# A change to a kernel

A Trainium2 kernel in raw Bass. Each change is traced through the code before it is run; then its result is given, and at the end why.

## The inputs

From the reference program:

~~~python
D_MODEL = 2048
BATCH = 1
SEQ = 256
DEPTH = 1
CONV_DIM = D_MODEL
CONV_WIDTH = 3
GDN_K_HEADS = 16
GDN_V_HEADS = 32
GDN_K_DIM = D_MODEL // GDN_K_HEADS
GDN_V_DIM = D_MODEL // GDN_V_HEADS
GDN_QK_WIDTH = GDN_K_HEADS * GDN_K_DIM
GDN_V_WIDTH = GDN_V_HEADS * GDN_V_DIM
GDN_CONV_WIDTH = 4
GDN_CHUNK = 64
FOX_HEADS = 16
FOX_DIM = D_MODEL // FOX_HEADS
FOX_WIDTH = FOX_HEADS * FOX_DIM
Q_BLOCK = 128
D_FF = 4 * D_MODEL
LN_EPS = 1e-5
NORM_EPS = 1e-6
DEEPNORM_ALPHA = (2 * DEPTH) ** 0.25
DEEPNORM_BETA = (8 * DEPTH) ** -0.25
SPLIT_SIZES = (CONV_DIM, CONV_DIM, CONV_DIM,
               GDN_QK_WIDTH, GDN_QK_WIDTH, GDN_V_WIDTH, GDN_V_WIDTH,
               GDN_V_HEADS, GDN_V_HEADS,
               FOX_WIDTH, FOX_WIDTH, FOX_WIDTH, FOX_HEADS,
               D_MODEL, D_MODEL, D_MODEL)
IN_WIDTH = sum(SPLIT_SIZES)
kernel_name = 'hybrid_conv_gdn_fox_gated_merge_deepnorm_adaln'
~~~

The reference program's inputs, by name, type and shape:

~~~text
x: float32 [1, 256, 2048]
c: float32 [1, 2048]
w_ada: float32 [1, 2048, 12288]
b_ada: float32 [1, 12288]
w_in: float32 [1, 2048, 26704]
conv_w: float32 [1, 3, 2048]
gdn_conv_w: float32 [1, 4, 6144]
gdn_a_log: float32 [1, 32]
gdn_dt_bias: float32 [1, 32]
gdn_norm_w: float32 [1, 64]
fox_f_bias: float32 [1, 16]
w_branch_a: float32 [1, 2048, 2048]
w_branch_b: float32 [1, 2048, 2048]
w_branch_c: float32 [1, 2048, 2048]
w_o: float32 [1, 2048, 2048]
ln1_g: float32 [1, 2048]
ln1_b: float32 [1, 2048]
w_ff1: float32 [1, 2048, 8192]
w_ff2: float32 [1, 8192, 2048]
ln2_g: float32 [1, 2048]
ln2_b: float32 [1, 2048]
~~~

## The kernel

This version passes the check below. Parts that the changes do not touch are left out, as marked.

~~~python
import concourse.bass as bass
from concourse import mybir
from contextlib import ExitStack
import math
F32 = mybir.dt.float32
F32R = mybir.dt.float32r
ALU = mybir.AluOpType
ACT = mybir.ActivationFunctionType
P = 128
S = 256
MT = S // P
D = 2048
KT = D // P
NC = 512
NCH = D // NC
BPC = NC // P
UK = 2
UPJ = KT // UK
RAWS = 4
PARTS = 4
LEAD = 3
U2 = 4
DFF = 4 * D
# ... lines 24 to 32 left out
TAPS_A, TAPS_G = 3, 4
LN_EPS, NORM_EPS = 1e-5, 1e-6
LOG_TERMS = 8
ALPHA = 2.0 ** 0.25
BIG = 1e30
NMOD = 6 * NCH
NMOD_FIRST = 2 * NCH
# ... lines 40 to 51 left out
MODS = 2
MMODS = NMOD - NMOD_FIRST - MODS * NCH
MAIN_RAW = MAIN_UNITS + MODS * UPJ
MOD_AFTER = (5, 7, 9, 11, 13, 15, 18, 21, 45, 47, 49, 51, 53, 55, 57, 60)
MERGES = 3 * NCH
MERGE_UNITS = MERGES * 2 * UPJ
# ... lines 58 to 60 left out
R_MERGE = R_MAIN + NCH * MAIN_RAW
R_OUT = R_MERGE + MERGE_UNITS + MMODS * UPJ
R_FF = R_OUT + NCH * UPJ
J_MERGE = NCH * len(MAIN_JOBS)
J_OUT = J_MERGE + 3 * NCH * 2
J_FF = J_OUT + NCH
FFQ = DFF // D
FF_JOBS = 2 * NCH
# ... lines 69 to 71 left out
AT_W, AT_D = (86, 91), (88, 93)
AT_Y, AT_Z, AT_X, AT_O = (95, 102), (96, 103), (98, 105), (99, 106)
AT_KS, AT_FK = 100, 108
# ... lines 75 to 80 stand in the diff
        g, half = divmod(n, 2)
        for m in range(UPJ):
            if half == 0 and g and m == UPJ // 2:
# ... lines 84 to 103 left out
def plain_place(u):
# ... lines 105 to 107 left out
        self.sem, self.per, self.made = sem, per, 0
    def value(self, i, k):
        return i * self.per + k
class Order:
    def __init__(self, eng, sem):
        self.eng, self.sem, self.base, self.i, self.pad, self.n, self.last = eng, sem, 0, 0, 0, 0, None
    def begin(self, i, pad):
        self.i, self.pad, self.n, self.last = i, pad, 0, None
    def do(self, ins, sig=None, k=None):
        if sig is None:
            self.n += 1
            ins.then_inc(self.sem, 1)
            self.last = (self.sem, self.i * self.pad + (self.base + self.n))
        else:
            sig.made += 1
            ins.then_inc(sig.sem, 1)
            self.last = (sig.sem, sig.value(self.i, k))
    def do_count(self, ins, sem, value):
        ins.then_inc(sem, 1)
        self.last = (sem, value)
    def after(self):
        if self.last is not None:
            self.eng.wait_ge(self.last[0], self.last[1])
            self.last = None
    def end(self, passes=1):
        assert self.n <= self.pad, (self.n, self.pad)
        self.after()
        if self.n:
            self.eng.wait_ge(self.sem, self.i * self.pad + (self.base + self.n))
        if self.pad > self.n:
            self.eng.sem_inc(self.sem, self.pad - self.n)
        self.base += passes * self.pad
        self.i = 0
def layer_program(nc, x, c, w_ada, b_ada, w_in, conv_w, gdn_conv_w, gdn_a_log, gdn_dt_bias,
# ... lines 142 to 144 left out
    with ctx:
# ... lines 146 to 157 left out
        w_hi = sb("w_hi", [P, PARTS, UK, NC], F32R)
        w_lo = sb("w_lo", [P, PARTS, UK, NC], F32R)
        u_hi = sb("u_hi", [P, KT, S], F32R)
        u_lo = sb("u_lo", [P, KT, S], F32R)
# ... lines 162 to 169 left out
        FQ = sb("FQ", [P, BPC, S])
        FK = sb("FK", [P, BPC, S])
# ... lines 172 to 174 left out
        TT = sb("TT", [P, KPC, QH, P])
# ... lines 176 to 184 left out
        VB = [VC[:, h, :].rearrange("p (t r c) -> p t r c", t=MT, r=2) for h in range(KPC)]
# ... lines 186 to 214 left out
        cur_cwa = sb("cur_cwa", [P, TAPS_A, BPC])
        eps_b = sb("eps_b", [P, 3])
# ... lines 217 to 239 left out
        z_hi = sb("z_hi", [P, KT, S], F32R, at=tmp_at)
        z_lo = sb("z_lo", [P, KT, S], F32R, at=tmp_at + 16384)
        merged = sb("merged", [P, MT, D], at=tmp_at + 32768)
        sig = sb("sig", [P, MT, NC], at=tmp_at + 49152)
        gated = sb("gated", [P, MT, NC], at=tmp_at + 53248)
        x1 = sb("x1", [P, MT, D], at=y_at)
        xr = sb("xr", [P, MT, D], at=y_at + 16384)
        gate_b = sb("gate_b", [P, D], at=y_at + 32768)
        u2_ring = sb("u2_ring", [P, U2, NC], at=y_at + 32768)
        ln_g = sb("ln_g", [P, D], at=y_at + 40960)
        ln_b = sb("ln_b", [P, D], at=tmp_at + 49152)
        gate2_b = sb("gate2_b", [P, D], at=tmp_at + 32768)
        ff_part = sb("ff_part", [P, MT, NC], at=tmp_at + 32768 + 8192)
        stats = sb("stats", [P, MT, NCH, 6], at=tmp_at + 57344)
        aggr = sb("aggr", [P, MT, 2], at=tmp_at + 57344 + 256)
        rstd = sb("rstd", [P, MT], at=tmp_at + 57344 + 288)
# ... lines 256 to 259 left out
        acc = [ctx.enter_context(nc.psum_tensor(f"acc{p}", [P, MT, NC], F32)) for p in range(2)]
        bank = [ctx.enter_context(nc.psum_tensor(f"bank{p}", [P, NC], F32)) for p in range(4)]
# ... lines 262 to 264 left out
        raw_free, hi_ready, lo_ready, units_used = (
            signal(n) for n in ("raw_free", "hi_ready", "lo_ready", "units_used"))
        acc_free = [signal(f"acc_free{p}") for p in range(2)]
        own = {n: ctx.enter_context(nc.semaphore(f"{n}_order")) for n in ("act", "dve", "pool")}
        met = {n: signal(f"{n}_met") for n in ("pe", "act", "dve", "pool")}
        c_in, x_in, p_in, g_in, ws_in, ln_in, stored, slots_granted, beta_out, beta_in, decay_out = (
            signal(n) for n in ("c_in", "x_in", "p_in", "g_in", "ws_in", "ln_in", "stored", "slots_granted",
# ... lines 272 to 275 left out
        N = {}
        for name, per in dict(
# ... lines 278 to 284 stand in the diff
                d_made=4, decay_made=4, kk_done=4, low_made=4, it_masked=4, tt_zero=1, yn_zero=1,
                inv_made=1, t_turned=2 * len(LEVELS), w_done=4 * len(LEVELS), w_made=4 * len(LEVELS),
                d_done=4 * len(LEVELS), tt_made=4 * len(LEVELS), vb_made=4,
                y_done=4 * MT, yn_made=4 * MT, z_done=4 * MT, r_made=4 * MT, x_done=4 * MT, vn_made=4 * MT,
                vs_made=4, s_made=4, ks_done=4, r1_made=4, qs_made=4, in_done=4 * MT, o0_made=4, o1_made=4,
# ... lines 290 to 296 stand in the diff
                macc_full=1, mcol_full=1, mod_full=1).items():
            N[name] = signal(name, per)
# ... lines 299 to 303 left out
        w_ff1_t = w_ff1[0].rearrange("(k p) n -> p k n", p=P)
# ... lines 305 to 323 left out
        def job_wait(eng, j):
            eng.wait_ge(units_used.sem, j * UPJ + (PARTS + UPJ))
        @block.sync
        def _(sp):
            def load(r, rl, src, k0, col):
                if not isinstance(col, int):
                    col = sp.snap(col)
                if not isinstance(k0, int):
                    k0 = sp.snap(k0)
                sp.wait_ge(raw_free.sem, r + 1)
                if isinstance(r, int) and RAWS <= r < len(FIRST) + RAWS:
                    kind, n, m = FIRST[r - RAWS]
                    if kind == "m":
                        sp.wait_ge(N["raw_summed"].sem, n * UPJ + m + 1)
                sp.sem_inc(slots_granted.sem, 1)
                sp.dma_start(raw[:, rl % RAWS, :, :], src[:, bass.ds(k0, UK), bass.ds(col, NC)]
                             ).then_inc(raw_ready[rl % RAWS].sem, 16)
# ... lines 341 to 379 left out
            with sp.Fori(0, NCH // 2) as i:
                for u in range(2 * UPJ):
                    load(i * (2 * UPJ) + (R_OUT + u), u, w_o_t, UK * (u % UPJ), i * (2 * NC) + u // UPJ * NC)
            with sp.Fori(0, FFQ) as q:
                for j in range(FF_JOBS):
                    for u in range(UPJ):
                        r = q * (FF_JOBS * UPJ) + (R_FF + j * UPJ + u)
                        if j < NCH:
# ... lines 388 to 395 stand in the diff
            sp.wait_ge(stored.sem, 16 * MT)
        @block.gpsimd
        def _(pool):
            o = Order(pool, own["pool"])
            g = nc.gpsimd
            o.begin(0, 60)
            o.do(g.memset(ident[:, :], 0.0))
# ... lines 403 to 463 left out
        def _(act):
            o = Order(act, own["act"])
            a = nc.scalar
            def activate(dst, src, func, name=None, k=None, **kw):
                o.do(a.activation(dst, src, func, **kw), N[name] if name else None, k)
            def hi_unit(n, u, r, rl):
                act.wait_ge(raw_ready[rl % RAWS].sem, r)
                act.wait_ge(units_used.sem, n + 1)
                a.activation(w_hi[:, u % PARTS, :, :], raw[:, rl % RAWS, :, :], ACT.Copy).then_inc(hi_ready.sem, 1)
            def slots(i, units, unit0, raws, raw0, place, count):
                def one():
                    s = count[0]
                    count[0] += 1
                    if s % 2 and s // 2 < units:
                        u = s // 2 + LEAD
                        rl = place(u)
                        hi_unit(i * units + (unit0 + u), u, i * (16 * raws // RAWS) + 16 * ((raw0 + rl) // RAWS + 1), rl)
                def go_on(times=1):
                    for _ in range(times):
                        one()
                return go_on
# ... lines 485 to 495 left out
            act.dma_start(rows[0:TAPS_A * KT, 3, :], conv_w[0].rearrange("w (r p) -> (w r) p", p=P)).then_inc(p_in.sem, 16)
            for at, n, src in ((0, VH, gdn_a_log), (VH, VH, gdn_dt_bias), (2 * VH, FH, fox_f_bias)):
                act.dma_start(gpar[:, at:at + n], src[0].partition_broadcast(P)).then_inc(g_in.sem, 16)
            act.dma_start(norm_w[:, :], gdn_norm_w[0].partition_broadcast(P)).then_inc(g_in.sem, 16)
# ... lines 500 to 524 left out
            for group in range(FIRST_GROUPS):
                act.wait_ge(N["mod_first"].sem, group + 1)
                for g in (2 * group, 2 * group + 1):
                    k = 2 * g
                    activate(uT[:, k, :], uT[:, k, :], ACT.Identity, "u_even", g + 1,
                             scale=mod[:, KT + k:KT + k + 1], bias=mod[:, k:k + 1])
# ... lines 531 to 541 left out
            for i in range(NCH):
# ... lines 543 to 550 left out
                def take_job(i, job, dst, func=ACT.Copy):
                    job_wait(act, i * len(MAIN_JOBS) + job)
                    o.do_count(a.activation(dst, acc[job % 2][:, :, :], func),
                               acc_free[job % 2].sem, i * (len(MAIN_JOBS) // 2) + (job // 2 + 2))
                def take_last(i):
                    act.wait_ge(N["c_turned"].sem, N["c_turned"].value(i, 2))
# ... lines 557 to 566 left out
                def load_decay():
                    for t in range(MT):
                        src = decay_d[t, i * VPC:(i + 1) * VPC, :].rearrange("(h r) c -> h (r c)", r=2)
                        act.dma_start(IT[:, :, 2 * t:2 * t + 2, :].rearrange("p h r c -> p h (r c)"),
                                      src.partition_broadcast(P)).then_inc(decay_in.sem, 16)
# ... lines 572 to 574 left out
                if i:
                    to(1)
                    take_last(i - 1)
                    act.wait_ge(N["c_turned"].sem, N["c_turned"].value(i - 1, 3))
# ... lines 579 to 594 left out
                if i == 0:
# ... lines 596 to 599 left out
                    act.wait_ge(N["beta_turned"].sem, 1)
                    activate(beta_T[0:VH, :, :], bank[0][0:VH, 0:MT * P].rearrange("p (m c) -> p m c", m=MT), ACT.Copy, scale=-1.0)
                    act.wait_ge(N["sums_done"].sem, 1)
# ... lines 603 to 611 left out
                    act.wait_ge(N["decay_left"].sem, 1)
# ... lines 613 to 729 left out
                for f in range(KPC):
                    for t in range(MT):
                        s_ = SC[:, f, t * P:(1 + 2 * t) * P]
                        activate(s_, s_, ACT.Copy, *(("prob_made", 1) if (f, t) == (KPC - 1, MT - 1) else ()),
                                 scale=fmax[:, 1, MT * f + t:MT * f + t + 1])
# ... lines 735 to 742 left out
                wait("c_turned", 1)
# ... lines 744 to 749 left out
                o.end(NCH if i == NCH - 1 else 0)
            o.begin(0, 4)
            take_last(NCH - 1)
            o.end()
            meet(act, "act", 1, o)
# ... lines 755 to 760 stand in the diff
                o.begin(0, 10)
                if b:
                    job_wait(act, J_MERGE + 2 * NCH * b - 1)
                hi_split(z_hi, yT[b], "y_hi", 4 * b + 1)
                o.end()
                o.begin(0, 10)
                for i in range(NCH):
                    g = b * NCH + i
                    while count[0] < g * 4 * UPJ + KT + 1:
                        next_slot()
                    j = J_MERGE + 2 * g
# ... lines 772 to 813 stand in the diff
                next_slot = slots(i, FF_JOBS * UPJ, J_FF * UPJ, FF_JOBS * UPJ, R_FF, plain_place, count)
                if i == 0:
                    for g in range(KT // 2):
# ... lines 817 to 819 left out
                            act.wait_ge(N["u2_lo"].sem, g - U2 + 1)
                        activate(u2(g, 0), bank[k % 4][:, 0:S], ACT.Identity, "u2_even", g + 1,
# ... lines 822 to 827 stand in the diff
                    o.end()
                    o.begin(0, 60)
                for j in range(NCH):
                    while count[0] < (j + 1) * KT:
                        next_slot()
                    job_wait(act, i * FF_JOBS + (J_FF + j))
                    if j:
                        act.wait_ge(N["h_turned"].sem, N["h_turned"].value(i, j))
                    o.do_count(a.activation(stage[:, :, :], acc[j % 2][:, :, :], ACT.Relu),
                               acc_free[j % 2].sem, i * (FF_JOBS // 2) + ((J_FF + j) // 2 + 2))
# ... lines 838 to 840 left out
                    act.wait_ge(N["h_turned"].sem, N["h_turned"].value(i, j + 1))
                    for h in range(2):
# ... lines 843 to 856 stand in the diff
            o = Order(dve, own["dve"])
            v = nc.vector
            def tt(dst, in0, in1, op, name=None, k=None):
                o.do(v.tensor_tensor(dst, in0, in1, op), N[name] if name else None, k)
            def ts(dst, in0, s1, s2, op0, op1=ALU.bypass, name=None, k=None):
                o.do(v.tensor_scalar(dst, in0, s1, s2, op0, op1), N[name] if name else None, k)
            def stt(dst, in0, scalar, in1, op0, op1, name=None, k=None):
                o.do(v.scalar_tensor_tensor(dst, in0, scalar, in1, op0, op1), N[name] if name else None, k)
            def copy(dst, src, name=None, k=None):
                o.do(v.tensor_copy(dst, src), N[name] if name else None, k)
            def lo_unit(n, u, rl):
                dve.wait_ge(hi_ready.sem, n + 1)
                dve.wait_ge(units_used.sem, n + 1)
                v.tensor_tensor(w_lo[:, u % PARTS, :, :], raw[:, rl % RAWS, :, :], w_hi[:, u % PARTS, :, :],
                                ALU.subtract).then_inc(lo_ready.sem, 1)
                dve.wait_ge(lo_ready.sem, n + 1)
# ... lines 873 to 885 left out
            def slots(i, units, unit0, raws, raw0, place, count):
                def one():
                    s = count[0]
                    count[0] += 1
                    if s % 2 and s // 2 < units:
                        u = s // 2 + LEAD
                        rl = place(u)
                        lo_unit(i * units + (unit0 + u), u, rl)
                        m = mod_after(u) if place is raw_place and u < MAIN_UNITS else None
                        if place is merge_place:
                            m = merge_mod_after(u)
                            if m is not None:
                                n = m // UPJ
                                if m % UPJ == 0 and n >= 2:
                                    dve.wait_ge(N["mcol_full"].sem, n - 1)
                                rl += 1
                                mod_unit(m % UPJ, 16 * ((raw0 + rl) // RAWS + 1), rl, macc[:, n % 2, :])
                                if m % UPJ == UPJ - 1:
                                    dve.sem_inc(N["macc_full"].sem, 1)
                        elif m is not None:
                            n = m // UPJ
                            if m % UPJ == 0 and (i or n >= 2):
                                dve.wait_ge(N["mcol_done"].sem, N["mcol_done"].value(i, n - 1))
                            rl += 1
                            mod_unit(m % UPJ, i * (16 * raws // RAWS) + 16 * ((raw0 + rl) // RAWS + 1), rl, macc[:, n % 2, :])
                            if m % UPJ == UPJ - 1:
                                dve.sem_inc(N["macc_ready"].sem, 1)
                def go_on(times=1):
                    for _ in range(times):
                        one()
                return go_on
# ... lines 917 to 964 left out
            for i in range(NCH):
# ... lines 966 to 997 left out
                def small_sums():
                    dve.wait_ge(N["sums_in"].sem, 1)
# ... lines 1000 to 1013 left out
                def taps(dst, srcs, w, ntap, sig_name, sig_k, between=0, first=0):
                    for n in range(first, ntap):
                        o.after()
                        for b in range(BPC):
                            tap = ntap - 1 - n
                            last = n == ntap - 1 and b == BPC - 1
                            args = (sig_name, sig_k) if last else (None, None)
                            if n == 0:
                                ts(dst[:, b, :], srcs(b), w(b, tap), None, ALU.mult, name=args[0], k=args[1])
                            else:
                                stt(dst[:, b, n:S], srcs(b)[:, 0:S - n], w(b, tap), dst[:, b, n:S], ALU.mult, ALU.add, *args)
                        next_slot(between)
# ... lines 1026 to 1031 left out
                def make_ya(i, count):
                    dve.wait_ge(N["c_turned"].sem, N["c_turned"].value(i, 3))
# ... lines 1034 to 1051 left out
                def take_heads():
                    dve.wait_ge(N["heads_made"].sem, 1)
# ... lines 1054 to 1130 left out
                for n, l in enumerate(LEVELS):
# ... lines 1132 to 1139 left out
                    for h in range(KPC):
                        wait("d_done", 4 * n + h + 1)
                        dst = second_halves(TT[:, h, :, :], l)
# ... lines 1143 to 1147 left out
                for t in range(MT):
                    to(AT_Z[t] + 1)
                    for h in range(KPC):
                        wait("z_done", 4 * t + h + 1)
                        for r in range(2):
                            dst = VB[h][low_rows, t, r, :]
                            stt(dst, bank[h][low_rows, r_cols(3 * P, r)], cur[low_rows, 2, t, 2 * h + r:2 * h + r + 1], dst,
                                ALU.mult, ALU.add, *(("r_made", 4 * t + h + 1) if r else ()))
                    if t == 0:
# ... lines 1157 to 1162 left out
                        for h in range(KPC):
                            wait("ks_done", h + 1)
                            for r in range(2):
                                dst = VB[h][:, 1, r, :]
# ... lines 1167 to 1211 left out
                for h in range(2):
                    for q in range(2):
                        copy(yT[2][:, bass.ds(i * BPC + 2 * h + q, 1), :].rearrange("p a b -> p (a b)"), bank[2 * h + q][:, 0:S],
                             *(("yc_made", 1) if (h, q) == (1, 1) else ()))
                to(AT_CH + 1)
                wait("cc_made", 1)
                wait("c_turned", 2)
                o.after()
# ... lines 1220 to 1226 stand in the diff
            make_ya(NCH - 1, NCH)
            o.end()
            meet(dve, "dve", 1, o)
            o.begin(0, 160)
            count = [0]
            next_slot = slots(0, MERGE_UNITS, J_MERGE * UPJ, 0, R_MERGE, merge_place, count)
            def merge_to(slot):
                while count[0] < slot:
                    next_slot()
                    n, at = divmod(count[0] - 6, MERGE_COLUMNS)
                    if at == 0 and 0 < n <= MMODS or count[0] == MERGE_UNITS * UK:
                        n = n - 1 if at == 0 else MMODS - 1
# ... lines 1239 to 1250 stand in the diff
                    dve.wait_ge(acc_free[0].sem, j // 2 + 2)
                    mg = merged[:, :, i * NC:(i + 1) * NC]
                    if b:
                        o.do_count(v.tensor_tensor(gated[:, :, :], sig[:, :, :], acc[1][:, :, :], ALU.mult), acc_free[1].sem, j // 2 + 2)
                        o.after()
                        o.do_count(v.tensor_tensor(mg, mg, gated[:, :, :], ALU.add), N["merged_made"].sem, g + 1)
                    else:
                        o.do_count(v.tensor_tensor(mg, sig[:, :, :], acc[1][:, :, :], ALU.mult), acc_free[1].sem, j // 2 + 2)
# ... lines 1259 to 1268 stand in the diff
            ts(scale2, scale2, 1.0, None, ALU.add)
            o.after()
            tt(lnc[:, :, :], lnc[:, :, :], scale2.unsqueeze(1).broadcast_to([P, 2, KT]), ALU.mult)
            o.after()
            tt(lnc[:, 1, :], lnc[:, 1, :], mod[:, 3 * KT:4 * KT], ALU.add)
            o.after()
            ts(ln_g[:, :], ln_g[:, :], ALPHA, None, ALU.mult)
# ... lines 1276 to 1309 stand in the diff
            for i in range(FFQ):
                if i:
                    o.begin(i, 20)
                count = [0]
                next_slot = slots(i, FF_JOBS * UPJ, J_FF * UPJ, FF_JOBS * UPJ, R_FF, plain_place, count)
                if i == 0:
                    for g in range(KT // 2):
                        k = 2 * g + 1
                        dve.wait_ge(N["xhat_turned"].sem, k + 1)
                        if g >= U2:
                            dve.wait_ge(N["u2_lo"].sem, g - U2 + 1)
# ... lines 1321 to 1326 stand in the diff
                    o.after()
                    for n in range(2 * NCH):
                        next_slot(2)
                        cols = slice(n // 2 * NC, (n // 2 + 1) * NC)
                        if n % 2 == 0:
                            tt(xr[:, :, cols], x1[:, :, cols], ln_g[:, cols].unsqueeze(1).broadcast_to([P, MT, NC]), ALU.mult)
# ... lines 1333 to 1338 left out
                for j in range(NCH):
                    while count[0] < (j + 1) * KT:
# ... lines 1341 to 1343 left out
                    dve.wait_ge(N["h_hi"].sem, N["h_hi"].value(i, j + 1))
                    for h in range(2):
# ... lines 1346 to 1351 stand in the diff
                    cols = slice((j - NCH) * NC, (j - NCH + 1) * NC)
                    gb = gate2_b[:, cols].unsqueeze(1).broadcast_to([P, MT, NC])
                    o.after()
                    o.do_count(v.tensor_tensor(ff_part[:, :, :], acc[j % 2][:, :, :], gb, ALU.mult), acc_free[j % 2].sem,
                               i * (FF_JOBS // 2) + ((J_FF + j) // 2 + 2))
                    o.after()
                    tt(xr[:, :, cols], xr[:, :, cols], ff_part[:, :, :], ALU.add)
# ... lines 1359 to 1369 stand in the diff
            o.after()
        @block.tensor
        def _(pe):
            t_ = nc.tensor
            def mm(dst, lhsT, rhs, start=True, stop=True):
                return t_.matmul(dst, lhsT, rhs, start=start, stop=stop)
            def turn(dst, src):
                return t_.transpose(dst, src, ident[:, :])
            def k_tile(n, u, q, dst, j, left):
                k = UK * (u % UPJ) + q
                hi, lo = left
                if q == 0:
                    pe.wait_ge(lo_ready.sem, n + 1)
                if k == 0:
                    pe.wait_ge(acc_free[dst].sem, j)
                sl = u % PARTS
                for m in range(MT):
                    ms = slice(m * P, (m + 1) * P)
                    mm(acc[dst][:, m, :], hi[:, k, ms], w_hi[:, sl, q, :], k == 0, False)
                    mm(acc[dst][:, m, :], hi[:, k, ms], w_lo[:, sl, q, :], False, False)
# ... lines 1390 to 1395 stand in the diff
                    count[0] += 1
                    if s < 2 * units:
                        job = s // KT
                        k_tile(i * units + (unit0 + s // 2), s // 2, s % 2, job % 2,
                               i * (units // UPJ // 2) + (unit0 // UPJ + job) // 2 + 1, left(job, s))
                def go_on(times=1):
                    for _ in range(times):
                        one()
                return go_on
            pe.sem_inc(units_used.sem, PARTS)
            pe.sem_inc(acc_free[0].sem, 1)
            pe.sem_inc(acc_free[1].sem, 1)
# ... lines 1408 to 1425 left out
            def first_unit(n, m):
# ... lines 1427 to 1431 left out
                mm(acc[1][0:1, n % 2, :], c_act[:, k:k + 1], raw[:, r % RAWS, 1, :], m == 0, m == UPJ - 1).then_inc(N["raw_summed"].sem, 1)
# ... lines 1433 to 1475 left out
            def small_sums():
                pe.wait_ge(N["logs_made"].sem, 1)
                pe.wait_ge(N["beta_made"].sem, 1)
                for m in range(MT):
                    last = turn(bank[0][0:VH, m * P:(m + 1) * P], heads[:, 2, m, :])
                last.then_inc(N["beta_turned"].sem, 1)
# ... lines 1482 to 1488 left out
                mm(bank[1][:, at + FH:at + 2 * FH], upper[:, :], sm2[:, 1, 2 * VH:NSM], False, True).then_inc(N["sums_done"].sem, 1)
            for i in range(NCH):
# ... lines 1491 to 1494 left out
                def wait_taken(i, job):
                    pe.wait_ge(acc_free[job % 2].sem, i * (len(MAIN_JOBS) // 2) + (job // 2 + 2))
# ... lines 1497 to 1519 left out
                if i:
                    pe.wait_ge(N["ya_made"].sem, i)
# ... lines 1522 to 1524 left out
                if i:
                    pe.wait_ge(N["ch_made"].sem, i)
# ... lines 1527 to 1628 left out
                for h in range(KPC):
                    wait("s_made", h + 1)
                    wait("o0_made", h + 1)
                    mm(bank[h][:, 3 * P:4 * P], KC[:, h, P:2 * P], ST[h]).then_inc(N["ks_done"].sem, 1)
# ... lines 1633 to 1688 left out
            def merge_left(job, s):
                if job % 2 == 0:
                    return u_hi, u_lo
# ... lines 1692 to 1699 stand in the diff
                    pe.wait_ge(N["mod_full"].sem, n - 3)
                for b in range(BPC):
# ... lines 1702 to 1717 stand in the diff
                        pe.wait_ge(N["gate_made"].sem, NCH)
                    for b in range(BPC):
# ... lines 1720 to 1732 stand in the diff
                pe.wait_ge(N["xhat_made"].sem, k // BPC + 1)
                if k >= 4:
                    pe.wait_ge(N["u2_odd" if k % 2 else "u2_even"].sem, k // 2 - 1)
                for m in range(MT):
                    last = turn(bank[k % 4][:, m * P:(m + 1) * P], x1[:, m, k * P:(k + 1) * P])
# ... lines 1738 to 1740 left out
            for i in range(FFQ):
                count = [0]
                def ff_left(job, s):
                    if i == 0 and job == 0 and s % 2 == 0:
                        pe.wait_ge(N["u2_lo"].sem, s // 2 + 1)
                    if job < NCH:
                        return u_hi, u_lo
                    if job == NCH and s % 2 == 0:
                        pe.wait_ge(N["h_lo"].sem, N["h_lo"].value(i, (s - NCH * KT) // 2 + 1))
                    return z_hi, z_lo
                next_slot = slots(i, FF_JOBS * UPJ, J_FF * UPJ, count, ff_left)
                if i == 0:
                    for k in range(6, KT):
# ... lines 1754 to 1759 stand in the diff
                        next_slot(2)
                        pe.wait_ge(N["squared"].sem, N["squared"].value(i, j + 1))
                        for b in range(BPC):
                            for m in range(MT):
                                last = turn(bank[2 * (j % 2) + b // 2][:, (b % 2) * S + m * P:(b % 2) * S + (m + 1) * P],
# ... lines 1765 to 1781 left out
~~~

## The check

Each version is built for the chip and then run in the instruction-level simulator with its race detector on. The run must end, and the outputs must be finite and agree with the reference within bounds. A version can fail by a data race, a semaphore race, a deadlock, NaN or inf, wrong values, a read of memory that it has not written, or a refusal by the build. The simulator fills memory that was never written with NaN and refuses most reads of bytes that still belong to an earlier tile.

## Change 1, to the kernel above

~~~diff
--- before.py
+++ after.py
@@ -75,6 +75,7 @@
 AT_SCORES, AT_YB, AT_PROB, AT_YC, AT_CC, AT_CH = 114, 122, 132, 136, 139, 146
 SLOTS = 2 * MAIN_UNITS
 BETA_UNIT = 24
+AT_HALF = NCH * KT - PARTS * UK
 AT_SMALL, AT_SUMS = KT + 1, 36
 def first_units():
     for n in range(NMOD_FIRST):
@@ -278,7 +279,7 @@
                 ident_made=1, masks_made=1, c_turned_in=1, c_made=1, x_turned=1, x_copied=1, rows_turned=1, rows_in=1,
                 macc_first=1, mcol_first=1, mod_first=1, raw_summed=1, row_in=1, u_even=1, u_odd=1,
                 u_hi_made=1, u_lo_made=1, small_done=1, small_in=1, small_neg=1, small_exp=1, small_sp=1, logs_made=1,
-                beta_made=1, beta_turned=1, sums_done=1, sums_in=1, decay_left=1, heads_made=1, ln_var=1, ln_rstd=1, out_made=1,
+                beta_made=1, beta_turned=1, sums_done=1, sums_in=1, decay_left=1, heads_made=1, ln_var=1, ln_root=1, half_done=1, out_made=1,
                 macc_ready=MODS, mcol_done=MODS, mod_made=MODS,
                 turned=3, taps_in=1, tap_made=3, conv_made=3, silu_made=3, sq_made=1, ssq_done=1, rn_made=1, qk_made=1,
                 tok_done=2, k_tok_in=1, v_tok_in=1,
@@ -290,7 +291,7 @@
                 osq_made=MT, rms_in=1, rms_out=1, rms_used=1, yb_tok=MT, yb_turned=1, yb_made=1,
                 f_turned=2, f_made=2, cum_done=1, bias_made=1, scores_done=1, fmax_made=1,
                 scored=1, fexp_made=1, finv_made=1, prob_made=1, prob_turned=1, probT_made=1, yc_done=1, yc_made=1,
-                c_turned=3, cc_made=1, ch_made=1, conv3_made=1, ya_made=1,
+                c_turned=3, cc_made=1, ch_made=1, ya_made=1,
                 y_hi=1, y_lo=1, z_turned=1, z_hi_made=1, z_lo_made=1, gate_done=1, gate_made=1,
                 merged_made=1, xhat_made=1, xhat_turned=1, u2_even=1, u2_odd=1, u2_hi=1, u2_lo=1,
                 base_made=1, squared=NCH, h_turned=NCH, h_hi=NCH, h_lo=UPJ,
@@ -388,8 +389,6 @@
                             load(r, u, w_ff1_t, UK * u, q * D + j * NC)
                         else:
                             load(r, u, w_ff2_t, q * KT + UK * u, (j - NCH) * NC)
-            for u in range(LEAD):
-                load(R_FF + FFQ * FF_JOBS * UPJ + u, u, w_ff1_t, UK * u, 0)
             for m in range(MT):
                 sp.wait_ge(N["out_made"].sem, m + 1)
                 sp.dma_start(out[0, m * P:(m + 1) * P, :], x1[:, m, :]).then_inc(stored.sem, 16)
@@ -755,6 +754,9 @@
             def hi_split(dst, src, name, first):
                 for n in range(4):
                     activate(dst[:, 4 * n:4 * n + 4, :], src[:, 4 * n:4 * n + 4, :], ACT.Copy, name, first + n)
+            def take_merged(n):
+                act.wait_ge(N["z_turned"].sem, n + 1)
+                activate(u_hi[:, 2 * n:2 * n + 2, :], bank[n % 4][:, :].rearrange("p (a b) -> p a b", a=2), ACT.Copy, "z_hi_made", n + 1)
             count = [0]
             next_slot = slots(0, MERGE_UNITS, J_MERGE * UPJ, 0, R_MERGE, merge_place, count)
             for b in range(3):
@@ -772,42 +774,53 @@
                     job_wait(act, j)
                     act.wait_ge(acc_free[1].sem, j // 2 + 1)
                     o.do_count(a.activation(sig[:, :, :], acc[0][:, :, :], ACT.Sigmoid), acc_free[0].sem, j // 2 + 2)
+                    if g == MERGES - 1:
+                        for n in range(6):
+                            while count[0] < g * 4 * UPJ + KT + 2 * n + 3:
+                                next_slot()
+                            take_merged(n)
                     while count[0] < (g + 1) * 4 * UPJ:
                         next_slot()
                 o.end()
             act.wait_ge(N["y_lo"].sem, 3 * 4)
             act.dma_start(x1[:, :, :], x[0].rearrange("(m p) n -> p m n", p=P)).then_inc(ln_in.sem, 16)
             act.dma_start(ln_g[:, :], ln1_g[0].partition_broadcast(P)).then_inc(ln_in.sem, 16)
-            o.begin(0, 40)
-            for n in range(8):
-                act.wait_ge(N["z_turned"].sem, n + 1)
-                activate(z_hi[:, 2 * n:2 * n + 2, :], bank[n % 4][:, :].rearrange("p (a b) -> p a b", a=2), ACT.Copy, "z_hi_made", n + 1)
+            o.begin(0, 100)
+            count = [0]
+            next_slot = slots(0, NCH * UPJ, J_OUT * UPJ, 0, R_OUT, plain_place, count)
+            def out_to(slot):
+                while count[0] < slot:
+                    next_slot()
+            out_to(5)
+            for n in (6, 7):
+                take_merged(n)
             act.wait_ge(N["merged_made"].sem, 3 * NCH)
             act.dma_start(ln_b[:, :], ln1_b[0].partition_broadcast(P)).then_inc(ln_in.sem, 16)
-            def gate_rows(which, dst):
-                for n in range(NCH):
+            out_to(9)
+            def gate_rows(which, dst, first):
+                for n in (first, first + 1):
                     act.wait_ge(N["gate_done"].sem, which * NCH + n + 1)
                     activate(dst[:, n * NC:(n + 1) * NC], bank[n][:, :], ACT.Copy, "gate_made", which * NCH + n + 1)
-            gate_rows(0, gate_b)
-            o.end()
-            with act.Fori(0, NCH // 2) as i:
-                count = [0]
-                next_slot = slots(i, 2 * UPJ, J_OUT * UPJ, 2 * UPJ, R_OUT, plain_place, count)
-                while count[0] < 4 * UPJ:
-                    next_slot()
-            def ln_scale(which):
-                act.wait_ge(N["ln_var"].sem, (which + 1) * MT)
-                activate(rstd[:, :], aggr[:, :, 1], ACT.Ln, bias=eps_b[:, 2:3])
-                o.after()
-                activate(rstd[:, :], rstd[:, :], ACT.Exp, "ln_rstd", which + 1, scale=-0.5)
-            o.begin(0, 60)
-            gate_rows(1, gate2_b)
-            ln_scale(0)
+            gate_rows(0, gate_b, 0)
+            gate_rows(0, gate_b, 2)
+            out_to(AT_HALF + 2)
+            def root(which, m):
+                act.wait_ge(N["ln_var"].sem, which * MT + m + 1)
+                activate(rstd[:, m:m + 1], aggr[:, m, 1:2], ACT.Sqrt, "ln_root", which * MT + m + 1, bias=eps_b[:, 2:3])
+            root(0, 0)
+            gate_rows(1, gate2_b, 0)
+            root(0, 1)
+            gate_rows(1, gate2_b, 2)
+            out_to(AT_HALF + 4)
             def make_hi(g):
                 act.wait_ge(N["u2_even"].sem, g + 1)
                 act.wait_ge(N["u2_odd"].sem, g + 1)
                 activate(u_hi[:, 2 * g:2 * g + 2, :], u2(g, 2), ACT.Copy, "u2_hi", g + 1)
             for i in range(FFQ):
+                if i == 1:
+                    act.wait_ge(N["base_made"].sem, 1)
+                    act.dma_start(ln_g[:, :], ln2_g[0].partition_broadcast(P)).then_inc(ln_in.sem, 16)
+                    act.dma_start(ln_b[:, :], ln2_b[0].partition_broadcast(P)).then_inc(ln_in.sem, 16)
                 if i:
                     o.begin(i, 60)
                 count = [0]
@@ -822,6 +835,8 @@
                                  scale=lnc[:, 0, k:k + 1], bias=lnc[:, 1, k:k + 1])
                         if g:
                             make_hi(g - 1)
+                        if 0 < g <= 2:
+                            out_to(AT_HALF + 2 * g + 2)
                         if g >= 2:
                             next_slot(2)
                     make_hi(KT // 2 - 1)
@@ -843,14 +858,12 @@
                         activate(z_hi[:, 4 * j + 2 * h:4 * j + 2 * h + 2, :],
                                  bank[2 * (j % 2) + h][:, :].rearrange("p (a b) -> p a b", a=2), ACT.Copy,
                                  *(("h_hi", j + 1) if h else ()))
-                while count[0] < FF_JOBS * KT:
+                while count[0] < FF_JOBS * KT - (2 * LEAD if i == FFQ - 1 else 0):
                     next_slot()
                 o.end(FFQ if i == FFQ - 1 else 0)
-            act.wait_ge(N["base_made"].sem, 1)
-            act.dma_start(ln_g[:, :], ln2_g[0].partition_broadcast(P)).then_inc(ln_in.sem, 16)
-            act.dma_start(ln_b[:, :], ln2_b[0].partition_broadcast(P)).then_inc(ln_in.sem, 16)
-            o.begin(0, 20)
-            ln_scale(1)
+            o.begin(0, 8)
+            for m in range(MT):
+                root(1, m)
             o.end()
         @block.vector
         def _(dve):
@@ -1220,7 +1233,7 @@
                 for h in range(2):
                     c2 = FQ[:, 2 * h:2 * h + 2, :].rearrange("p a b -> p (a b)")
                     tt(c2, c2, bank[2 + h][:, :], ALU.mult, *(("ch_made", 1) if h else ()))
-                taps(FK, lambda b: FQ[:, b, :], lambda b, tap: cur_cwa[:, tap, b:b + 1], TAPS_A, "conv3_made", 1)
+                taps(FK, lambda b: FQ[:, b, :], lambda b, tap: cur_cwa[:, tap, b:b + 1], TAPS_A, None, None)
                 to(SLOTS)
                 o.end(NCH if i == NCH - 1 else 0)
             o.begin(0, 4)
@@ -1239,12 +1252,20 @@
                         k = (NMOD - MMODS + n) * BPC
                         dve.wait_ge(N["mcol_full"].sem, n + 1)
                         tt(mod[:, k:k + BPC], bank[n % 4][:, 0:BPC], bada[:, k:k + BPC], ALU.add, "mod_full", n + 1)
+            def lower_merged(n):
+                dve.wait_ge(N["z_hi_made"].sem, n + 1)
+                tt(u_lo[:, 2 * n:2 * n + 2, :].rearrange("p a b -> p (a b)"), bank[n % 4][:, :],
+                   u_hi[:, 2 * n:2 * n + 2, :].rearrange("p a b -> p (a b)"), ALU.subtract, "z_lo_made", n + 1)
             for b in range(3):
                 for n in range(4):
                     dve.wait_ge(N["y_hi"].sem, 4 * b + n + 1)
                     tt(z_lo[:, 4 * n:4 * n + 4, :], yT[b][:, 4 * n:4 * n + 4, :], z_hi[:, 4 * n:4 * n + 4, :], ALU.subtract, "y_lo", 4 * b + n + 1)
                 for i in range(NCH):
                     g = b * NCH + i
+                    if g == MERGES - 1:
+                        for n in range(6):
+                            merge_to(g * 4 * UPJ + KT + 2 * n + 4)
+                            lower_merged(n)
                     merge_to((g + 1) * 4 * UPJ)
                     j = J_MERGE + 2 * g
                     job_wait(dve, j + 1)
@@ -1259,10 +1280,15 @@
                         o.after()
                         dve.sem_inc(N["merged_made"].sem, 1)
             o.end()
-            for n in range(8):
-                dve.wait_ge(N["z_hi_made"].sem, n + 1)
-                tt(z_lo[:, 2 * n:2 * n + 2, :].rearrange("p a b -> p (a b)"), bank[n % 4][:, :],
-                   z_hi[:, 2 * n:2 * n + 2, :].rearrange("p a b -> p (a b)"), ALU.subtract, "z_lo_made", n + 1)
+            count = [0]
+            next_slot = slots(0, NCH * UPJ, J_OUT * UPJ, 0, R_OUT, plain_place, count)
+            def out_to(slot):
+                while count[0] < slot:
+                    next_slot()
+            out_to(5)
+            for n in (6, 7):
+                lower_merged(n)
+            out_to(9)
             dve.wait_ge(ln_in.sem, 16 * 3)
             o.begin(0, 8)
             scale2 = mod[:, 4 * KT:5 * KT]
@@ -1276,34 +1302,46 @@
             ts(ln_b[:, :], ln_b[:, :], ALPHA, None, ALU.mult)
             o.end()
             dve.wait_ge(N["gate_made"].sem, NCH)
-            with dve.Fori(0, NCH // 2) as i:
-                o.begin(i, 8)
-                count = [0]
-                next_slot = slots(i, 2 * UPJ, J_OUT * UPJ, 2 * UPJ, R_OUT, plain_place, count)
-                for j in range(2):
-                    while count[0] < (j + 1) * KT:
-                        next_slot()
-                    job_wait(dve, i * 2 + (J_OUT + j))
-                    cols = bass.ds(i * (2 * NC) + j * NC, NC)
-                    gb = gate_b[:, cols].unsqueeze(1).broadcast_to([P, MT, NC])
-                    o.do_count(v.tensor_tensor(xr[:, :, cols], acc[j][:, :, :], gb, ALU.mult), acc_free[j].sem, i + (J_OUT // 2 + 2))
-                    o.after()
-                    stt(xr[:, :, cols], x1[:, :, cols], ALPHA, xr[:, :, cols], ALU.mult, ALU.add)
-                    o.after()
-                    for m in range(MT):
-                        o.do(v.bn_stats(stats[:, m, bass.ds(i * 2 + j, 1), :].rearrange("p a b -> p (a b)"), xr[:, m, cols]))
-                    o.after()
-                o.end(NCH // 2)
-            o.begin(0, 60)
-            def ln_statistics(which):
+            o.begin(0, 200)
+            def normalise(which, m, cols):
+                o.do(v.bn_stats(stats[:, m, NCH - 1, :], xr[:, m, cols]))
+                o.after()
+                o.do(v.bn_aggr(aggr[:, m, :], stats[:, m, :, :].rearrange("p a b -> p (a b)")), N["ln_var"], which * MT + m + 1)
+                dve.wait_ge(N["ln_root"].sem, which * MT + m + 1)
+                o.do(v.reciprocal(rstd[:, m:m + 1], rstd[:, m:m + 1]))
+                o.after()
+            def xhat(m, n):
+                ts(x1[:, m, n * NC:(n + 1) * NC], xr[:, m, n * NC:(n + 1) * NC], aggr[:, m, 0:1], rstd[:, m:m + 1],
+                   ALU.subtract, ALU.mult, *(("xhat_made", n + 1) if m else ()))
+            for j in range(NCH - 1):
+                out_to((j + 1) * KT)
+                job_wait(dve, J_OUT + j)
+                cols = slice(j * NC, (j + 1) * NC)
+                gb = gate_b[:, cols].unsqueeze(1).broadcast_to([P, MT, NC])
+                o.do_count(v.tensor_tensor(xr[:, :, cols], acc[j % 2][:, :, :], gb, ALU.mult), acc_free[j % 2].sem, j // 2 + J_OUT // 2 + 2)
+                o.after()
+                stt(xr[:, :, cols], x1[:, :, cols], ALPHA, xr[:, :, cols], ALU.mult, ALU.add)
+                o.after()
                 for m in range(MT):
-                    o.do(v.bn_aggr(aggr[:, m, :], stats[:, m, :, :].rearrange("p a b -> p (a b)")), N["ln_var"], which * MT + m + 1)
-                dve.wait_ge(N["ln_rstd"].sem, which + 1)
-            ln_statistics(0)
-            for n in range(NCH):
-                for m in range(MT):
-                    ts(x1[:, m, n * NC:(n + 1) * NC], xr[:, m, n * NC:(n + 1) * NC], aggr[:, m, 0:1], rstd[:, m:m + 1],
-                       ALU.subtract, ALU.mult, *(("xhat_made", n + 1) if m else ()))
+                    o.do(v.bn_stats(stats[:, m, j, :], xr[:, m, cols]))
+                o.after()
+            out_to(AT_HALF + 2)
+            cols = slice((NCH - 1) * NC, NCH * NC)
+            for m in range(MT):
+                if m:
+                    job_wait(dve, J_OUT + NCH - 1)
+                    o.do_count(v.tensor_tensor(xr[:, m, cols], acc[1][:, m, :], gate_b[:, cols], ALU.mult), acc_free[1].sem,
+                               (NCH - 1) // 2 + J_OUT // 2 + 2)
+                else:
+                    dve.wait_ge(N["half_done"].sem, 1)
+                    tt(xr[:, m, cols], acc[1][:, m, :], gate_b[:, cols], ALU.mult)
+                o.after()
+                stt(xr[:, m, cols], x1[:, m, cols], ALPHA, xr[:, m, cols], ALU.mult, ALU.add)
+                o.after()
+                normalise(0, m, cols)
+                for n in range(2 if m else NCH):
+                    xhat(m, n)
+            out_to(AT_HALF + 4)
             def make_lo(g):
                 dve.wait_ge(N["u2_hi"].sem, g + 1)
                 tt(u_lo[:, 2 * g:2 * g + 2, :], u2(g, 2), u_hi[:, 2 * g:2 * g + 2, :], ALU.subtract, "u2_lo", g + 1)
@@ -1321,6 +1359,9 @@
                         ts(u2(g, 1), bank[k % 4][:, 0:S], lnc[:, 0, k:k + 1], lnc[:, 1, k:k + 1], ALU.mult, ALU.add, name="u2_odd", k=g + 1)
                         if g:
                             make_lo(g - 1)
+                        if 0 < g <= 2:
+                            xhat(1, g + 1)
+                            out_to(AT_HALF + 2 * g + 4)
                         if g >= 2:
                             next_slot(2)
                     make_lo(KT // 2 - 1)
@@ -1346,6 +1387,8 @@
                         tt(z_lo[:, 4 * j + 2 * h:4 * j + 2 * h + 2, :].rearrange("p a b -> p (a b)"), bank[2 * (j % 2) + h][:, :],
                            z_hi[:, 4 * j + 2 * h:4 * j + 2 * h + 2, :].rearrange("p a b -> p (a b)"), ALU.subtract, "h_lo", 2 * j + h + 1)
                 for j in range(NCH, FF_JOBS):
+                    if i == FFQ - 1 and j == FF_JOBS - 1:
+                        break
                     while count[0] < (j + 1) * KT:
                         next_slot()
                     job_wait(dve, i * FF_JOBS + (J_FF + j))
@@ -1359,11 +1402,23 @@
                     o.after()
                     for m in range(MT):
                         o.do(v.bn_stats(stats[:, m, j - NCH, :], xr[:, m, cols]))
+                if i == FFQ - 1:
+                    while count[0] < FF_JOBS * KT - 2 * LEAD:
+                        next_slot()
                 o.end(FFQ if i == FFQ - 1 else 0)
             o.begin(0, 60)
-            ln_statistics(1)
             dve.wait_ge(ln_in.sem, 16 * 5)
+            cols = slice((NCH - 1) * NC, NCH * NC)
             for m in range(MT):
+                if m:
+                    job_wait(dve, J_FF + FFQ * FF_JOBS - 1)
+                else:
+                    dve.wait_ge(N["half_done"].sem, 2)
+                tt(ff_part[:, m, :], acc[1][:, m, :], gate2_b[:, cols], ALU.mult)
+                o.after()
+                tt(xr[:, m, cols], xr[:, m, cols], ff_part[:, m, :], ALU.add)
+                o.after()
+                normalise(1, m, cols)
                 stt(xr[:, m, :], xr[:, m, :], aggr[:, m, 0:1], ln_g[:, :], ALU.subtract, ALU.mult)
                 o.after()
                 stt(x1[:, m, :], xr[:, m, :], rstd[:, m:m + 1], ln_b[:, :], ALU.mult, ALU.add, "out_made", m + 1)
@@ -1390,6 +1445,23 @@
                     last = mm(acc[dst][:, m, :], lo[:, k, ms], w_hi[:, sl, q, :], False, k == KT - 1)
                 if q == UK - 1:
                     last.then_inc(units_used.sem, 1)
+            def last_units(n, dst, left):
+                hi, lo = left
+                for m in range(MT):
+                    ms = slice(m * P, (m + 1) * P)
+                    for v in range(PARTS):
+                        if m == 0:
+                            pe.wait_ge(lo_ready.sem, n + v + 1)
+                        sl = (n + v) % PARTS
+                        for q in range(UK):
+                            k = KT + (v - PARTS) * UK + q
+                            mm(acc[dst][:, m, :], hi[:, k, ms], w_hi[:, sl, q, :], False, False)
+                            mm(acc[dst][:, m, :], hi[:, k, ms], w_lo[:, sl, q, :], False, False)
+                            last = mm(acc[dst][:, m, :], lo[:, k, ms], w_hi[:, sl, q, :], False, k == KT - 1)
+                        if m == MT - 1:
+                            last.then_inc(units_used.sem, 1)
+                    if m == 0:
+                        last.then_inc(N["half_done"].sem, 1)
             def slots(i, units, unit0, count, left):
                 def one():
                     s = count[0]
@@ -1692,8 +1764,23 @@
                 if s % 4 == 0:
                     pe.wait_ge(N["y_lo"].sem, 4 * (job // (2 * NCH)) + s % KT // 4 + 1)
                 return z_hi, z_lo
+            def turn_merged(n):
+                pe.wait_ge(N["merged_made"].sem, 2 * NCH + n // 2 + 1)
+                if n >= 4:
+                    pe.wait_ge(N["z_lo_made"].sem, n - 3)
+                for q in range(2):
+                    k = 2 * n + q
+                    for m in range(MT):
+                        last = turn(bank[n % 4][:, q * S + m * P:q * S + (m + 1) * P], merged[:, m, k * P:(k + 1) * P])
+                last.then_inc(N["z_turned"].sem, 1)
             next_slot = slots(0, MERGE_UNITS, J_MERGE * UPJ, count, merge_left)
             for n in range(MMODS):
+                if n == MMODS - 1:
+                    pe.wait_ge(N["mod_full"].sem, n)
+                    for t in range(6):
+                        next_slot((MERGES - 1) * 4 * UPJ + KT + 2 * t + 2 - count[0])
+                        turn_merged(t)
+                    pe.wait_ge(N["z_lo_made"].sem, 4)
                 next_slot(min((n + 1) * MERGE_COLUMNS + 4, MERGE_UNITS * UK - 2) - count[0])
                 pe.wait_ge(N["macc_full"].sem, n + 1)
                 if n >= 4:
@@ -1702,16 +1789,6 @@
                     last = mm(bank[n % 4][:, b:b + 1], macc[:, n % 2, b * P:(b + 1) * P], ones[:, 0:1])
                 last.then_inc(N["mcol_full"].sem, 1)
             next_slot(MERGE_UNITS * UK - count[0])
-            pe.wait_ge(N["mod_full"].sem, MMODS)
-            for n in range(8):
-                pe.wait_ge(N["merged_made"].sem, 2 * NCH + n // 2 + 1)
-                if n >= 4:
-                    pe.wait_ge(N["z_lo_made"].sem, n - 3)
-                for q in range(2):
-                    k = 2 * n + q
-                    for m in range(MT):
-                        last = turn(bank[n % 4][:, q * S + m * P:q * S + (m + 1) * P], merged[:, m, k * P:(k + 1) * P])
-                last.then_inc(N["z_turned"].sem, 1)
             def gate_rows(which, at):
                 for n in range(NCH):
                     if which:
@@ -1720,13 +1797,21 @@
                         k = at + n * BPC + b
                         last = mm(bank[n][:, b * P:(b + 1) * P], mod[:, k:k + 1].broadcast_to([P, P]), ident[:, :])
                     last.then_inc(N["gate_done"].sem, 1)
+            count = [0]
+            def out_left(job, s):
+                if job == 0 and s % 2 == 0:
+                    pe.wait_ge(N["z_lo_made"].sem, s // 2 + 1)
+                return u_hi, u_lo
+            next_slot = slots(0, NCH * UPJ, J_OUT * UPJ, count, out_left)
+            next_slot(4)
+            pe.wait_ge(N["mod_full"].sem, MMODS)
+            for n in (6, 7):
+                turn_merged(n)
+            next_slot(4)
             pe.wait_ge(N["z_lo_made"].sem, 8)
             gate_rows(0, 2 * KT)
-            with pe.Fori(0, NCH // 2) as i:
-                count = [0]
-                next_slot = slots(i, 2 * UPJ, J_OUT * UPJ, count, lambda job, s: (z_hi, z_lo))
-                for _ in range(4 * UPJ):
-                    next_slot()
+            next_slot(AT_HALF - count[0])
+            last_units((J_OUT + NCH) * UPJ - PARTS, 1, (u_hi, u_lo))
             gate_rows(1, 5 * KT)
             pe.wait_ge(N["gate_made"].sem, 2 * NCH)
             def turn_xhat(k):
@@ -1754,6 +1839,10 @@
                         next_slot()
                         turn_xhat(k)
                 for j in range(FF_JOBS):
+                    if i == FFQ - 1 and j == FF_JOBS - 1:
+                        next_slot(FF_JOBS * KT - PARTS * UK - count[0])
+                        last_units((J_FF + FFQ * FF_JOBS) * UPJ - PARTS, 1, (z_hi, z_lo))
+                        break
                     while count[0] < (j + 1) * KT:
                         next_slot()
                     if j < NCH:
~~~

### Trace

1. Hunks in order.
 - `AT_HALF = NCH*KT - PARTS*UK` = 64-8 = 56.
 - Signals: `ln_rstd` becomes `ln_root`, `half_done` is new, `conv3_made` goes.
 - Sync: the last LEAD dummy loads go.
 - ACT: `take_merged` writes u_hi from bank[n%4], six times inside the last merge group. The out projection is unrolled with `out_to`. `root` is a Sqrt per row tile. `out_to` is called inside the FF loop at i == 0. The ln2 loads move to i == 1. The last slots are trimmed by 2*LEAD.
 - DVE: `lower_merged` writes u_lo. The Fori becomes a Python loop, followed by half-tile normalisation, `xhat`, and `out_to` inside the FF loop.
 - PE: `last_units`, `turn_merged`, `out_left`, and the break in the last FF job.

2. Merge turning. For g = 11, job 22 fills slots 352..367 and reads u; job 23 fills 368..383 and reads z. PE runs to slot 370+2t, then `turn_merged(t)`. Can ACT overwrite u_hi while job 22 reads it? ACT waits `z_turned` >= n+1, put on a transpose issued after job 22. The Trainium skill's TensorE page says matmuls complete in program order, so the job 22 reads are over. `lower_merged` follows `z_hi_made`, so u_lo is equally safe.

3. Data for those turns. t = 0,1 wait `merged_made` 9; 2,3 wait 10; 4,5 wait 11. Group g gives g+1, so t = 5 needs g = 10, which is finished before DVE reaches the end of g = 11. Chunk n//2 holds columns 2n and 2n+1. The values are complete.

4. Slot lockstep at g = 11. PE before turn n has used units 0..184+n. DVE at count 372+2n has done slot 371+2n, unit 188+n, whose `units_used` wait needs units up to 184+n complete. That is met exactly. ACT at 371+2n has split unit 187+n. DVE's unit 188+n comes from ACT's slot 371+2n, after `take_merged(n)`, which needs only PE's turn n. No cycle.

5. Banks. MMODS = 24-8-8 = 8. Before the turns PE waits `mod_full` >= 7, so banks 0..2 and the old bank 3 are read out. The last column uses bank[3] after `z_lo_made` >= 4, the reader of turn 3. Turns 6 and 7 use banks 2 and 3 after `mod_full` 8 and `z_lo_made` 3 and 4. Closed.

6. Start of the out projection. PE takes 4 slots (units 0,1, with `z_lo_made` 1 and 2), turns 6 and 7, then 4 more. ACT and DVE `out_to(5)` prepare units 3 and 4; unit 4 needs unit 0 used, which PE has done. `out_to(9)` reaches unit 6, which needs units 0..2 used. PE supplies four. Then come gate rows and `gate_made`. This advances.

7. Half tile. PE runs 56 slots, 28 units, then `last_units` needs units 28..31. ACT and DVE both call `out_to(58)`: slot 57 gives u = 28+3 = 31, whose ring wait needs unit 27 used. Good. `half_done` is put on the last m = 0 matmul; DVE then reads acc[1][:,0,:] while PE writes acc[1][:,1,:]. Each half is 512 fp32 = 2 KiB, its own bank, so no collision.

8. Normalisation. DVE posts `ln_var` 1, ACT's root(0,0) posts `ln_root` 1, and DVE takes the reciprocal. `gate_rows(1, gate2_b, 0)` waits on PE, which waits on nothing from DVE's second row tile there. Then root(0,1). Both reach `out_to(60)`: slot 59, u = 32, which is FF unit 0 (the out projection has units 0..31). FF units 1 and 2 are meant to come from out slots 61 and 63.

9. Are those two slots run later? In DVE the FF loop starts with
 `count = [0]`
 `next_slot = slots(i, FF_JOBS * UPJ, J_FF * UPJ, ...)`
 and then, at g = 1 and 2, calls `out_to(AT_HALF + 2 * g + 4)`. `out_to` is a nested function whose `count` and `next_slot` are variables of the enclosing `_`, looked up when it is called. Both have been rebound by then. It therefore advances the FF generator from count 0 to 62, not the out generator from 60 to 62. ACT has the same shape: `out_to(AT_HALF + 2 * g + 2)` at g = 1 runs FF slots 0..59.

10. Consequence, with B = J_FF*UPJ. The first FF slot with work is s = 1, u = 0+LEAD = 3. Nothing emits the split of FF units 1 and 2 on either engine. Before this point `hi_ready` and `lo_ready` each stand at B+1.

11. ACT at g = 1, after `make_hi(0)`, emits `hi_unit(B+3)`: `units_used` >= B+4 holds (all earlier units plus PARTS = 4), and it brings `hi_ready` to B+2. Next is `hi_unit(B+4)`, which needs FF unit 0 used. PE can do that: `lo_ready` >= B+1 holds, and `u2_lo` 1 comes from DVE's `make_lo(0)`, ahead of its `out_to`. `hi_ready` can reach B+3. Then `hi_unit(B+5)` waits `units_used` >= B+6, FF unit 1 used.

12. DVE at g = 1 does `make_lo(0)`, `xhat(1, 2)`, then `lo_unit(B+3)`, which first does `dve.wait_ge(hi_ready.sem, n + 1)`, that is >= B+4. The value is at most B+3, and ACT stops before the next increment.

13. PE at slot 2 (FF unit 1) waits `u2_lo` >= 2 and, behind that, `lo_ready` >= B+2. The values are 1 and B+1, and only DVE raises them. So DVE waits for ACT, ACT for PE, and PE for DVE. Raw loading can only tighten this. The cycle holds on every schedule.

14. Would old bindings have rescued it? Not fully: ACT's largest target is 56+4+2 = 62, so out slot 63, FF unit 2, would still be missing there, while DVE asks for 64. Either reading leaves the hi stream one or two units short.

15. Aliases before that point: gate_b and u2_ring share bytes, but ACT's first `u2` write waits on transposes that need `xhat_made` 1, posted by DVE after its last gate_b read. The trimmed tail at FFQ-1 (6 slots on ACT and DVE, matching the removed loads) is never reached.

16. Weighing. The merge turning, the banks and the half tile are closed by `z_turned`, `z_lo_made` and `half_done`. The certain fault is `out_to` driving the rebound FF slots, so FF units 1 and 2 are never split and the three engines lock at the start of the FF phase. The version should hang.

Verdict before the run: it deadlocks (chance of passing: 3 in 100).

### Result

The version deadlocked.

~~~text
DeadlockException: Deadlock detected!
simulate(): machine quiescent with 5 timeline(s) still parked — deadlock:
  Core 0: SP waits for DVE, DVE waits for ACT, ACT waits for SP.
  The program has branches, so an instruction said to be still to come may never run.
  Core 0: SP is stuck at I-2525 (EventSemaphore, just before kernel.py:340): raw_free (Sem104) is 741 and must be >= 742. DVE I-12430 (EventSemaphore, just before kernel.py:883) would add 1, but comes 2 instructions after I-12427, where DVE is stuck; 252 more instructions would add to it.
  Core 0: DVE is stuck at I-12427 (EventSemaphore, just before kernel.py:883): hi_ready (Sem105) is 547 and must be >= 548. ACT I-5946 (Activation, kernel.py:471) would add 1, but comes 1 instruction after I-5945, where ACT is stuck; 250 more instructions would add to it.
  Core 0: ACT is stuck at I-5945 (EventSemaphore, just before kernel.py:471): raw_ready1 (Sem101) is 2960 and must be >= 2976. SP I-2494 (DMACopy, kernel.py:340) adds 16 on each pass of its loop, and SP is stuck in that loop at I-2525; 15 more instructions would add to it.
  Core 0: PL is stuck at I-26821 (EventSemaphore): barrier_Pool_Activation_PE_DVE_SP_gather (Sem96) is 0 and must be >= 4. SP I-26818 (Drain, just after kernel.py:394) would add 1, but comes 240 instructions after I-2525, where SP is stuck; 3 more instructions would add to it.
  ... the rest is left out
~~~

## Trying a fix

Steps 9 to 11 found it. `hi_ready` 547 is B+3 for B = 544; DVE needs 548. ACT, at FF unit 5, stops one wait earlier, on `raw_ready1`; SP lacks `raw_free` 742 because DVE never frees unit 1. Step 14's short ACT target also needs mending.

~~~diff
--- before.py
+++ after.py
@@ -789,5 +789,5 @@
             count = [0]
             next_slot = slots(0, NCH * UPJ, J_OUT * UPJ, 0, R_OUT, plain_place, count)
-            def out_to(slot):
+            def out_to(slot, count=count, next_slot=next_slot):
                 while count[0] < slot:
                     next_slot()
@@ -837,5 +837,5 @@
                             make_hi(g - 1)
                         if 0 < g <= 2:
-                            out_to(AT_HALF + 2 * g + 2)
+                            out_to(AT_HALF + 2 * g + 4)
                         if g >= 2:
                             next_slot(2)
@@ -1283,5 +1283,5 @@
             count = [0]
             next_slot = slots(0, NCH * UPJ, J_OUT * UPJ, 0, R_OUT, plain_place, count)
-            def out_to(slot):
+            def out_to(slot, count=count, next_slot=next_slot):
                 while count[0] < slot:
                     next_slot()
~~~

Bound at definition, `out_to` runs slots 61 and 63 on both engines, so FF units 1 and 2 are split before FF slot 1 takes unit 3. Their ring waits need only out units 29 and 30, which `last_units` finishes before any `turn_xhat`. The remaining risk is code not yet reached: the second `last_units`, the trimmed slots and the moved ln2 loads. Their counts come out even, so a pass is likely. Chance of passing: 86 in 100.

The patched version passed the check.

The run confirms the patch: no deadlock, and the FF phase, its trimmed tail and the moved ln2 loads pass (simulator only; not run on a chip). It cures the fault and takes back no part of the change. The default arguments and ACT's `+ 4` were not tested apart; by the code, ACT's old target still leaves out slot 63 unrun. The line where `lo_unit` raises `raw_free` and the length of `MAIN_JOBS` are left out. The first is read from the message, and B = 544 from its 548, taken as B+4.

## Why change 1 failed

The deciding rule is Python's: a nested function looks up the enclosing function's names when it is called, while a default argument keeps what was bound at definition. In the starting kernel the out projection ran all its slots in a `Fori` before the FF loop rebound anything. The emitted waits cannot be met on a chip either, so a run there would hang; not run.

The trace in hindsight. Steps 9, 10 and 12 decided it and hold.

Step 13 is false in "ACT for PE". `hi_unit` waits `raw_ready` before `units_used`, and the message has ACT waiting for SP. So the cycle that step 13 names never forms, though the stop holds on every schedule. Step 11's "`hi_unit(B+5)` waits `units_used` >= B+6" names a wait never reached; the raw wait stands first. Step 16's "the three engines lock" repeats that cycle; the reported one is SP, DVE and ACT, and PE only waits on it.

Step 14's recount, 62 on ACT against 64 on DVE, points to a second fault, shown by the code and not by a run of its own, which the patched version lacks by its `+ 4`. Step 15's claim on ACT's first `u2` write rests partly on left-out lines.

To carry over. When a nested helper reads names of its enclosing function, such as `count` and `next_slot`, and is called after those names have been rebound, in a loop or not, check which object it uses at each call; here, which generator it advances. Then compare its final target on every engine that feeds the same unit stream.
